# A change to a kernel

A Trainium2 kernel in Tile for eight cores. Each change is traced through the code before it is run; then its result is given, and at the end why.

## The inputs

From the reference program:

~~~python
D_MODEL = 1024
BATCH = 1
SEQ = 256
DEPTH = 2
N_HEADS = 8
HEAD_DIM = 64
V_HEAD_DIM = 2 * HEAD_DIM
ATTN_QK_W = N_HEADS * 2 * HEAD_DIM
ATTN_V_W = N_HEADS * V_HEAD_DIM
Q_BLOCK = 128
CONV_W = 1024
CONV_K = 3
NUM_BUCKETS = 32
MAX_DISTANCE = 128
FF_DENSE = 2816
N_EXPERTS = 8
TOP_K = 2
FF_EXPERT = 3584
RMS_EPS = 1e-6
IN_W = 2 * ATTN_QK_W + ATTN_V_W + 3 * CONV_W + 2 * D_MODEL
N_DENSE_LAYERS = (DEPTH + 1) // 2
N_MOE_LAYERS = DEPTH // 2
kernel_name = "hybrid_diffattn_shortconv_moe_trunk"
_drawn_inputs = setup_float32
def setup_float32(seed: int = 0) -> dict:
    key = jax.random.key(0)
    ks = jax.random.split(key, 17)
    f32 = jnp.float32
    nrm = lambda k, shape, s: (jax.random.normal(k, shape, f32) * s)
    x = jax.random.normal(ks[0], (BATCH, SEQ, D_MODEL), f32)
    rel_bias = nrm(ks[1], (NUM_BUCKETS, N_HEADS), 0.5)
    mix_norm_g = 1.0 + nrm(ks[2], (DEPTH, D_MODEL), 0.02)
    w_in = nrm(ks[3], (DEPTH, D_MODEL, IN_W), D_MODEL ** -0.5)
    lam_qk = nrm(ks[4], (DEPTH, 4, HEAD_DIM), 0.1)
    subln_g = 1.0 + nrm(ks[5], (DEPTH, V_HEAD_DIM), 0.02)
    conv_w = nrm(ks[6], (DEPTH, CONV_K, CONV_W), CONV_K ** -0.5)
    w_o_attn = nrm(ks[7], (DEPTH, ATTN_V_W, D_MODEL), ATTN_V_W ** -0.5)
    w_o_conv = nrm(ks[8], (DEPTH, CONV_W, D_MODEL), CONV_W ** -0.5)
    w_o = nrm(ks[9], (DEPTH, D_MODEL, D_MODEL), D_MODEL ** -0.5)
    ffn_norm_g = 1.0 + nrm(ks[10], (DEPTH, D_MODEL), 0.02)
    dense_w_gate_up = nrm(ks[11], (N_DENSE_LAYERS, D_MODEL, 2 * FF_DENSE), D_MODEL ** -0.5)
    dense_w_down = nrm(ks[12], (N_DENSE_LAYERS, FF_DENSE, D_MODEL), FF_DENSE ** -0.5)
    router_w = nrm(ks[13], (N_MOE_LAYERS, D_MODEL, N_EXPERTS), D_MODEL ** -0.5)
    expert_w_gate_up = nrm(ks[14], (N_MOE_LAYERS, N_EXPERTS, D_MODEL, 2 * FF_EXPERT), D_MODEL ** -0.5)
    expert_w_down = nrm(ks[15], (N_MOE_LAYERS, N_EXPERTS, FF_EXPERT, D_MODEL), FF_EXPERT ** -0.5)
    final_norm_g = 1.0 + nrm(ks[16], (D_MODEL,), 0.02)
    return {"x": x, "rel_bias": rel_bias, "mix_norm_g": mix_norm_g, "w_in": w_in,
            "lam_qk": lam_qk, "subln_g": subln_g, "conv_w": conv_w,
            "w_o_attn": w_o_attn, "w_o_conv": w_o_conv, "w_o": w_o,
            "ffn_norm_g": ffn_norm_g, "dense_w_gate_up": dense_w_gate_up,
            "dense_w_down": dense_w_down, "router_w": router_w,
            "expert_w_gate_up": expert_w_gate_up, "expert_w_down": expert_w_down,
            "final_norm_g": final_norm_g}
def setup_float32(seed=0):
    import zlib
    import numpy as np
    out = dict(_drawn_inputs(seed))
    spreads = {}
    factors = {}
    for name, (base, spread) in spreads.items():
        noise = np.random.default_rng([zlib.crc32(name.encode()), seed]).standard_normal(out[name].shape)
        drawn = base * np.exp(spread * noise) if base else spread * noise
        out[name] = __import__('jax').numpy.asarray(drawn.astype(out[name].dtype))
    for name, factor in factors.items():
        out[name] = (out[name] * factor).astype(out[name].dtype)
    return out
def setup_inputs():
    return {k: jnp.asarray(v).astype(jnp.bfloat16) for k, v in setup_float32(0).items()}
~~~

## The kernel

This version passes the check below. Parts that the changes do not touch are left out, as marked.

~~~python
import math
import numpy as np
import ml_dtypes
import concourse.bass as bass
import concourse.tile as tile
from concourse import mybir
BF = mybir.dt.bfloat16
F32 = mybir.dt.float32
H = mybir.dt.float16
I32 = mybir.dt.int32
U32 = mybir.dt.uint32
ALU = mybir.AluOpType
ACT = mybir.ActivationFunctionType
AX = mybir.AxisListType
CORES = ("core_a", "core_b", "hbm")
GROUPS = [list(range(8))]
EPS = 1e-6
FFD = 352
NCH = 14
CAP = 96
# ... lines 21 to 41 left out
def _consts():
    oh = np.zeros((33, 384), np.float32)
    for j in range(384):
        d = 255 - j
        if d >= 0:
            oh[_bucket(d), j] = 8.0
        else:
            oh[32, j] = -1e30
    return oh.astype(ml_dtypes.bfloat16)
def kernel(tc, ins, outs):
    nc = tc.nc
    out = outs[0]
    V, S, P, T = nc.vector, nc.scalar, nc.gpsimd, nc.tensor
# ... lines 55 to 67 left out
    es = ExitStack()
    with es:
        cp = es.enter_context(tc.sbuf_pool(name="cp", bufs=1))
        wp = es.enter_context(tc.sbuf_pool(name="wp", bufs=1))
        ring = es.enter_context(tc.sbuf_pool(name="ring", bufs=NRING))
        wk = es.enter_context(tc.sbuf_pool(name="wk", bufs=1))
        acc = es.enter_context(tc.psum_pool(name="acc", bufs=4))
# ... lines 75 to 82 stand in the diff
            if len(hist) >= OUTSTANDING:
                tc.add_manual_dep(
                    ins_.ins, hist[-OUTSTANDING].ins.name,
                    mybir.DependencyInfo(mybir.DependencyClass.Sync, mybir.DependencyReason.DATA),
                    reason="bounded load queue")
            hist.append(ins_)
            return ins_
        def pk(ap):
            return ap.rearrange("(p k) c -> p k c", k=8)
# ... lines 92 to 99 stand in the diff
            last = {}
            for i in list(nc.cur_bb.bb.instructions):
                if getattr(i, 'engine', None) not in (mybir.EngineType.PE, mybir.EngineType.DVE, mybir.EngineType.Activation):
                    continue
                p = last.get(i.engine)
                if p is not None:
                    tc.add_manual_dep(i, p.name, mybir.DependencyInfo(
                        mybir.DependencyClass.NoSync, mybir.DependencyReason.DATA), reason="program order")
# ... lines 108 to 113 stand in the diff
                T.matmul(wps[:], lhsT=wsrc[:, 0:128], rhs=wsrc[:], start=True, stop=True)
        warm(7)
        xt = cp.tile([128, 2, 1024], BF, name="xt")
# ... lines 117 to 134 stand in the diff
        V.memset(onesf[:], 1.0)
        w_in = {}
        def load_win(l):
            src = pk(ins["w_in"][l])
            for k in range(8):
                t = wtile()
                bulk(t[:], src[:, k, :])
                w_in[l, k] = t
        wo = {}
        def load_wo(l):
            for nm in ("w_o_conv", "w_o_attn", "w_o"):
                t = wtile()
                t3 = t[:].rearrange("p (k c) -> p k c", k=8)
# ... lines 148 to 153 stand in the diff
        gsrc = pk(ins["dense_w_gate_up"][0]).rearrange("p k (t c) -> p k t c", t=2)
        wgu = []
        for k in range(8):
            t = wtile()
            t3 = t[:, 0:2 * FFD].rearrange("p (t c) -> p t c", t=2)
            bulk(t3, gsrc[:, k, :, bass.ds(pid_sp * FFD, FFD)])
            wgu.append(t3)
        wdn = []
        dsrc = ins["dense_w_down"][0]
        for j in range(3):
# ... lines 164 to 166 left out
            wdn.append(t)
        iof = cp.tile([128, 264], F32, name="iof")
        nc.sync.dma_start(iof[:], iod[:, :])
        iota1, iota8, identf = iof[:, 0:128], iof[:, 128:136], iof[:, 136:264]
        gfb = cp.tile([128, 128], BF, name="gfb")
        nc.sync.dma_start(gfb[:], ins["final_norm_g"][:].unsqueeze(0).to_broadcast([128, 128]))
        wrt = cp.tile([128, 8, 8], BF, name="wrt")
        nc.sync.dma_start(wrt[:], pk(ins["router_w"][0]))
        load_win(1)
        load_wo(1)
        g32 = cp.tile([128, 4, 8], F32, name="g32")
        V.tensor_copy(g32[:], gsm[:])
        xT, xss = [], []
        for h in range(2):
            ps = aux.tile([128, 8, 128], BF, name="xtp", tag="aux")
            xv = xt[:, h, :].rearrange("t (p k) -> t k p", k=8)
            for k in range(8):
                T.transpose(ps[:, k, :], xv[:, k, :], identb)
            t = wk.tile([128, 8, 128], H, name=f"xa{h}", tag=f"xa{h}")
            for i in range(2):
# ... lines 187 to 192 stand in the diff
            xss.append(ss)
        def rb_(name, shape):
            return cp.tile(shape, H, name=name)
        zr = [rb_(f"zr{h}", [128, 8, 128]) for h in range(2)]
        cr = [rb_(f"cr{h}", [128, 8, 128]) for h in range(2)]
        ar = [rb_(f"ar{h}", [128, 8, 128]) for h in range(2)]
        mr = [rb_(f"mr{h}", [128, 8, 128]) for h in range(2)]
        pr = [rb_(f"pr{h}", [128, 8, 128]) for h in range(2)]
        fr = cp.tile([128, 8, 132], F32, name="fr")
        x1r = [[rb_(f"x1r{i}{h}", [128, 8, 128]) for h in range(2)] for i in range(2)]
        yr = x1r[1][0]
        shared = [t[:] for t in (*zr, *cr, *ar, *mr, *pr, fr, *x1r[0], *x1r[1])]
# ... lines 205 to 215 left out
        A2A = "R p S f -> S p R f"
        REMAP = "R (a b) f -> S (R a) b f"
        def sig(o, e):
            S.activation(e, e, ACT.Ln, bias=1.0)
            S.activation(o, e, ACT.Exp, scale=-1.0)
        def sq_of(xa, h):
            sq = wk.tile([128, 8, 128], H, name="sq", tag=f"sq{h}")
            V.tensor_tensor(sq[:], xa[:], xa[:], ALU.mult)
            return sq
        def rs_of(sq, h):
            ps = aux.tile([128, 128], F32, name="ssp", tag="aux")
            for k in range(8):
                T.matmul(ps[:], lhsT=ones, rhs=sq[:, k, :], start=(k == 0), stop=(k == 7))
            r = wk.tile([128, 128], F32, name="rs", tag=f"rs{h}")
            rsq(r[:], ps[:], 1.0 / 1024)
            return r
        qz = []
        for h in range(2):
            t = cp.tile([128, 2, 128], H, name=f"qz{h}")
            P.memset(t[:], 0.0)
            qz.append(t)
        def z_mm(pss, l, xa, h, k, m, first):
            T.matmul(pss[m // 4][:, m % 4, :], lhsT=w_in[l, k][:, m * 128:(m + 1) * 128], rhs=xa[h][:, k, :],
                     start=first, stop=(k == 7), skip_group_check=True)
        def z_out(pss, r, h):
            zs = wk.tile([128, 8, 128], H, name=f"zs{h}", tag=f"zs{h}")
            for i in range(2):
                V.tensor_tensor(zs[:, 4 * i:4 * i + 4, :], pss[i][:], r[:].unsqueeze(1).to_broadcast([128, 4, 128]), ALU.mult)
            xchg(zr[h][:], zs[:], A2A, a2a=True)
        st = {}
        def conv(l, h):
# ... lines 247 to 263 stand in the diff
            S.activation(g[:], zr[h][:, 6:8, :], ACT.Exp, scale=-1.0)
            sig(g[:], g[:])
            st[f"tg{h}"] = g
        def vt(h):
            ps = aux.tile([128, 128], H, name="vps", tag="aux")
            T.transpose(ps[:], zr[h][:, 2, :], ident)
            v = wk.tile([128, 128], H, name=f"v{h}", tag=f"v{h}")
            S.activation(v[:], ps[:], ACT.Copy)
            st[f"v{h}"] = v
        def at1(l, h):
            nk = 128 * (h + 1)
            sp = acc.tile([128, 2, 256], F32, name="sp", tag="acc")
            for m in range(2):
                T.matmul(sp[:, m, :nk], lhsT=ident, rhs=bias[:, 256 - nk:256], start=(m == 0), stop=False, skip_group_check=True)
            for m in range(2):
                V.tensor_copy(qz[h][64 * m:64 * m + 64, m, :], zr[h][64 * m:64 * m + 64, 0, :])
            for m in range(2):
                for kb in range(h + 1):
                    T.matmul(sp[:, m, kb * 128:(kb + 1) * 128], lhsT=qz[h][:, m, :],
                             rhs=zr[kb][:, 1, :], start=False, stop=True, skip_group_check=True)
            nmx = wk.tile([128, 2], F32, name="nmx", tag=f"nmx{h}")
            V.tensor_reduce(nmx[:], sp[:, :, :nk], AX.X, ALU.max)
            V.tensor_scalar(nmx[:], nmx[:], -0.125, None, ALU.mult)
            st["sp", h], st["nmx", h] = sp, nmx
        def at2(l, h):
            nk = 128 * (h + 1)
            sp, nmx = st["sp", h], st["nmx", h]
            pe = wk.tile([128, 2, 256], F32, name="pe", tag=f"pe{h}")
            sm = wk.tile([128, 2], F32, name="sm", tag=f"sm{h}")
            for m in (1, 0):
                S.activation(pe[:, m, :nk], sp[:, m, :nk], ACT.Exp, bias=nmx[:, m:m + 1], scale=0.125, accum_out=sm[:, m:m + 1])
            st["pe", h], st["sm", h] = pe, sm
        def at3(l, h):
            nk = 128 * (h + 1)
            pe, sm = st["pe", h], st["sm", h]
            rc = wk.tile([128, 2], F32, name="rc", tag=f"rc{h}")
            V.reciprocal(rc[:, 1:2], sm[:, 1:2])
            V.scalar_tensor_tensor(rc[:, 0:1], rc[:, 1:2], nlam[:, l:l + 1], sm[:, 0:1], ALU.mult, ALU.mult)
            w = wk.tile([128, 256], H, name="wd", tag=f"wd{h}")
            V.scalar_tensor_tensor(w[:, :nk], pe[:, 1, :nk], rc[:, 0:1], pe[:, 0, :nk], ALU.mult, ALU.add)
            wtp = aux.tile([128, 2, 128], H, name="wtp", tag="aux")
            for kb in range(h + 1):
                T.transpose(wtp[:, kb, :], w[:, kb * 128:(kb + 1) * 128], ident)
            wT = wk.tile([128, 2, 128], H, name="wT", tag=f"wT{h}")
            V.tensor_copy(wT[:, :h + 1, :], wtp[:, :h + 1, :])
# ... lines 309 to 314 stand in the diff
            V.tensor_scalar(dg[:], ident, e0[:], None, ALU.mult)
            osq = wk.tile([128, 128], H, name="osq", tag=f"osq{h}")
            S.activation(osq[:], op[:, 0, :], ACT.Square)
# ... lines 318 to 324 stand in the diff
            S.activation(orr[:], oss[:], ACT.Ln, scale=1.0 / 128)
            S.activation(orr[:], orr[:], ACT.Exp, scale=-0.5)
            a = wk.tile([128, 128], H, name=f"a{h}", tag=f"a{h}")
            V.scalar_tensor_tensor(a[:], op[:, 0, :], smf[:, 6 + l:7 + l], orr[:], ALU.mult, ALU.mult)
            xchg(ar[h][:], a[:], REMAP, sizes={"b": 8})
        def oconv_mm(l, h):
            cps = aux.tile([128, 128], F32, name="cps", tag="aux")
            for k in range(8):
                T.matmul(cps[:], lhsT=wo["w_o_conv", l][:, k, :], rhs=cr[h][:, k, :], start=(k == 0), stop=(k == 7))
            st["cps", h] = cps
        def oconv_v(h):
            mc = wk.tile([128, 128], F32, name=f"mc{h}", tag=f"mc{h}")
            V.tensor_tensor(mc[:], st["cps", h][:], st[f"tg{h}"][:, 1, :], ALU.mult)
            st["mc", h] = mc
        def oattn(l, h):
# ... lines 340 to 345 stand in the diff
            V.tensor_tensor(mb[:], ma[:], st["mc", h][:], ALU.add)
            xchg(mr[h][:], mb[:], REMAP, sizes={"b": 8})
        def add_res(ps, h, dst, nm):
            xb = wk.tile([128, 128], H, name=f"xb{h}", tag=f"xb{h}")
            V.tensor_tensor(xb[:], ps[:], xres[h][:], ALU.add)
            xchg(dst[h][:], xb[:], REMAP, sizes={"b": 8})
            xn = cp.tile([128, 128], F32, name=f"{nm}{h}")
            V.tensor_tensor(xn[:], ps[:], xres[h][:], ALU.add)
            xres[h] = xn
        def oproj(l, h, dst):
            ops = aux.tile([128, 128], F32, name="ops", tag="aux")
            for k in range(8):
                T.matmul(ops[:], lhsT=wo["w_o", l][:, k, :], rhs=mr[h][:, k, :], start=(k == 0), stop=(k == 7))
            add_res(ops, h, dst, f"xn{l}")
        def fold_gu(ks):
            for k in ks:
                f = wgu[k].bitcast(H)
                V.tensor_scalar(f, wgu[k], g32[:, 2, k:k + 1], None, ALU.mult)
                wgu[k] = f
        def fold_in(ks):
            for k in ks:
                f = w_in[1, k][:].bitcast(H)
# ... lines 368 to 403 stand in the diff
            sq = sq_of(xa[h], h)
            gps = []
            for j in range(3):
                n = min(128, FFD - 128 * j)
                gp = acc.tile([128, 2, 256], F32, name="gp", tag="acc")
                gps.append(gp)
                for t in range(2):
                    for k in range(8):
                        T.matmul(gp[:n, t, :128], lhsT=wgu[k][:, t, 128 * j:128 * j + n], rhs=xa[h][:, k, :],
                                 start=(k == 0), stop=(k == 7), skip_group_check=True)
# ... lines 414 to 423 stand in the diff
                th = wk.tile([128, 128], F32, name="th", tag=f"th{j}")
                S.activation(th[:n], gs[:n, 0, :], ACT.Exp, scale=-1.0)
# ... lines 426 to 436 stand in the diff
            dps = [acc.tile([128, 4, 128], F32, name="dps", tag="acc") for _ in range(2)]
            for j in range(3):
                n = min(128, FFD - 128 * j)
                for m in range(8):
                    T.matmul(dps[m // 4][:, m % 4, :], lhsT=wdn[j][:n, m * 128:m * 128 + 128], rhs=hid[:n, j, :],
                             start=(j == 0 and m % 4 == 0), stop=(j == 2), skip_group_check=True)
            V.tensor_copy(pb[:, 0:4, :], dps[0][:])
            S.activation(pb[:, 4:8, :], dps[1][:], ACT.Copy)
            xchg(pr[h][:], pb[:], A2A, a2a=True)
        def ffn_sum(h, dst):
            sps = aux.tile([128, 128], F32, name="sps", tag="aux")
            for k in range(8):
# ... lines 449 to 456 stand in the diff
        S.dma_start(smr[:, 0:6].rearrange("p (a b) -> p a b", a=6), ins["conv_w"][:, :, :].rearrange("l k (c o) -> c (l k) o", o=1))
        S.dma_start(smr[:, 6:8].rearrange("p (a b) -> p a b", a=2), ins["subln_g"][:, :].rearrange("l (c o) -> c l o", o=1))
        r0 = []
        dgx = []
        for h in range(2):
            d = wk.tile([128, 128], F32, name="dgx", tag=f"dgx{h}")
            V.tensor_scalar(d[:], ident, xss[h][:], None, ALU.mult)
            dgx.append(d)
        smf = cp.tile([128, 8], F32, name="smf")
        V.tensor_copy(smf[:], smr[:, 0:8])
        for l in range(2):
            V.tensor_scalar(smf[:, 6 + l:7 + l], smf[:, 6 + l:7 + l], 1.0 - lam_init[l], None, ALU.mult)
# ... lines 469 to 473 left out
        V.tensor_reduce(lsm[:], lpr[:].rearrange("p a b c -> p (a b) c"), AX.X, ALU.add)
        lex = cp.tile([1, 4], F32, name="lex")
        S.activation(lex[:], lsm[:], ACT.Exp)
        lam1 = cp.tile([1, 2], F32, name="lam1")
        for l in range(2):
            V.tensor_tensor(lam1[:, l:l + 1], lex[:, 2 * l + 1:2 * l + 2], lex[:, 2 * l:2 * l + 1], ALU.subtract)
            V.tensor_scalar(lam1[:, l:l + 1], lam1[:, l:l + 1], -lam_init[l], None, ALU.add)
        onef = cp.tile([1, 128], F32, name="onef")
        V.memset(onef[:], 1.0)
        for k, zh in ((0, 0), (1, 0), (0, 1), (2, 0), (3, 0), (1, 1), (4, 0), (2, 1),
                      (5, 0), (6, 0), (3, 1), (7, 0), (4, 1), (5, 1), (6, 1), (7, 1)):
            for m in range(8):
                z_mm(zp[zh], 0, xT, zh, k, m, k == 0 and m % 4 == 0)
            if (k, zh) == (3, 0):
                for h in range(2):
                    ps = aux.tile([128, 128], F32, name="ssp", tag="aux")
                    T.matmul(ps[:], lhsT=onesf[:], rhs=dgx[h][:], start=True, stop=True)
# ... lines 491 to 506 stand in the diff
                nlam = cp.tile([128, 2], F32, name="nlam")
                V.tensor_copy(nlam[:], lps[:, 0:2])
            if (k, zh) in ((7, 0), (7, 1)):
                z_out(zp[zh], r0[zh], zh)
        xres = []
        for h in range(2):
            ps = aux.tile([128, 128], BF, name="xrp", tag="aux")
            T.transpose(ps[:], xr[:, h, :], identb)
            t = cp.tile([128, 128], F32, name=f"xres{h}")
            V.tensor_copy(t[:], ps[:])
            xres.append(t)
# ... lines 518 to 532 stand in the diff
            for m in range(8):
                for k in range(8):
                    z_mm(pss, 1, x1r[1], h, k, m, k == 0)
                if m == 1:
                    r = rs_of(sq, h)
# ... lines 538 to 544 stand in the diff
        def wr_prep(i):
            if i == 0:
# ... lines 547 to 552 stand in the diff
        egu = pk(ins["expert_w_gate_up"][0, 0])
        edn = ins["expert_w_down"][0, 0].rearrange("(c j p) d -> c p j d", j=2, p=128)
        def load_chunk(c):
            g_, u_, d_ = [], [], []
            for hf in range(2):
                for lst, off in ((g_, 0), (u_, 3584)):
                    t = wtile()
                    t3 = t[:].rearrange("p (k c) -> p k c", k=4)
                    bulk(t3, egu[:, 4 * hf:4 * hf + 4, off + 256 * c:off + 256 * c + 256])
                    lst.append(t3)
            for hf in range(2):
                t = wtile()
                bulk(t[:], edn[c][:, hf, :])
                d_.append(t)
            return g_, u_, d_
        for c in range(NCH):
            g_, u_, d_ = load_chunk(c)
# ... lines 570 to 575 stand in the diff
            lg = aux.tile([128, 16], F32, name="lg", tag="aux")
            for k in range(8):
                T.matmul(lg[:], lhsT=xa[h][:, k, :], rhs=wr2[:, k, :], start=(k == 0), stop=(k == 7))
            tp = acc.tile([128, 8, 128], H, name="tp", tag="acc")
            for k in range(8):
                T.transpose(tp[:, k, :], xa[h][:, k, :], ident)
            l0 = wk.tile([128, 8], F32, name="l0", tag="l0")
            V.tensor_copy(l0[:], lg[:, 8:16])
            lo = wk.tile([128, 8], F32, name="lo", tag="lo")
            V.tensor_tensor(lo[:], lg[:, 0:8], l0[:], ALU.add)
            mx = wk.tile([128, 8], F32, name="mx", tag=f"mx{h}")
            mi = wk.tile([128, 8], U32, name="mi", tag="mi")
            V.max_with_indices(mx[:], mi[:], lo[:])
            ix = wk.tile([128, 2], F32, name="ix", tag=f"ix{h}")
            V.tensor_copy(ix[:], mi[:, 0:2])
            s2 = wk.tile([128, 8], F32, name="s2", tag=f"s2{h}")
            V.tensor_scalar(s2[:], iota8, ix[:, 1:2], None, ALU.is_equal)
# ... lines 593 to 607 stand in the diff
            T.matmul(pp[:], lhsT=utri, rhs=sl[:], start=(h == 0), stop=True)
            p1 = cp.tile([128, 8], F32, name=f"pos{h}")
            V.scalar_tensor_tensor(p1[:], pp[:], 1.0, sl[:], ALU.add, ALU.mult)
            pos1.append(p1)
# ... lines 612 to 625 stand in the diff
            for k in range(4):
# ... lines 627 to 636 stand in the diff
            mx, (ix, s2), rt = mxs[h], ixs[h], rts[h]
            df = wk.tile([128, 1], F32, name="df", tag="df")
            V.tensor_tensor(df[:], mx[:, 0:1], mx[:, 1:2], ALU.subtract)
            V.tensor_tensor(df[:], df[:], rt[:], ALU.mult)
            th = wk.tile([128, 1], F32, name="gth", tag="gth")
            S.activation(th[:], df[:], ACT.Exp, scale=-1.0)
            gg = wk.tile([128, 2], F32, name="gg", tag="gg")
            V.tensor_scalar(gg[:, 0:1], th[:], 1.0, None, ALU.add)
            V.reciprocal(gg[:, 0:1], gg[:, 0:1])
            V.tensor_tensor(gg[:, 1:2], th[:], gg[:, 0:1], ALU.mult)
# ... lines 647 to 649 left out
            V.tensor_scalar(c1[:], iota8, ix[:, 0:1], gg[:, 0:1], ALU.is_equal, ALU.mult)
            V.tensor_tensor(c[:], c[:], c1[:], ALU.add)
            cw.append(c)
        sds = []
        def st_v(h, e0):
            for e in range(4):
                d = wk.tile([128, CAP], H, name="sd", tag="sd", bufs=4)
                V.tensor_scalar(d[:], iota1[:, :CAP], pos1[h][:, e0 + e:e0 + e + 1], cw[h][:, e0 + e:e0 + e + 1], ALU.is_equal, ALU.mult)
                sds.append(d)
        def st_t(h, e0):
            tp = aux.tile([128, 4, 128], H, name="stp", tag="aux")
            for e in range(4):
                T.transpose(tp[:CAP, e, :], sds.pop(0)[:], ident)
            S.activation(ST[:CAP, h, e0:e0 + 4, :], tp[:CAP], ACT.Copy)
        def xtok(h):
            ps = aux.tile([128, 128], F32, name="xkp", tag="aux")
            T.transpose(ps[:], xres[h][:], identf)
            t = cp.tile([128, 128], F32, name=f"xtk{h}")
            V.tensor_copy(t[:], ps[:])
            xtk.append(t)
# ... lines 670 to 672 left out
        def count():
            ps = aux.tile([128, 8], F32, name="cnt", tag="aux")
            for h in range(2):
                T.matmul(ps[:], lhsT=ones, rhs=sel[h][:], start=(h == 0), stop=(h == 1))
            mxc = wk.tile([128, 1], F32, name="mxc", tag="mxc")
            V.tensor_reduce(mxc[:], ps[:], AX.X, ALU.max)
            V.tensor_scalar(flag[:], mxc[0:1, :], float(CAP), None, ALU.is_gt)
        def fill(c):
# ... lines 681 to 691 left out
            elif c == 11:
                V.memset(fs[:, 130:132], 0.0)
                for h in range(2):
                    w_ = cp.tile([128, 2], F32, name=f"ow{h}")
                    V.tensor_copy(w_[:, 0:1], pos1[h][:, bass.ds(pid_v, 1)])
                    V.tensor_copy(w_[:, 1:2], cw[h][:, bass.ds(pid_v, 1)])
                    V.tensor_scalar(w_[:, 0:1], w_[:, 0:1], float(CAP), w_[:, 1:2], ALU.is_gt, ALU.mult)
                    ow.append(w_)
        yps = [aux.tile([128, 512], F32, name=f"yp{i}", tag="aux") for i in range(2)]
        hids = {}
        def down(c):
            for jj in range(2):
                for i in range(2):
                    T.matmul(yps[i][:CAP], lhsT=hids[c][:, jj, :], rhs=wd[c][jj][:, 512 * i:512 * i + 512],
                             start=(c == 0 and jj == 0), stop=(c == NCH - 1 and jj == 1))
        for c in range(NCH):
            gp = acc.tile([128, 2, 2, 128], F32, name="gp", tag="acc")
            for t, w in ((0, wg), (1, wu)):
                for jj in range(2):
                    for k in range(8):
                        T.matmul(gp[:, t, jj, :CAP], lhsT=w[c][k // 4][:, k % 4, jj * 128:jj * 128 + 128], rhs=he[:, k, :],
                                 start=(k == 0), stop=(k == 7), skip_group_check=True)
            th = wk.tile([128, 2, CAP], F32, name="eth", tag=f"pe{c % 2}")
            S.activation(th[:], gp[:, 0, :, :CAP], ACT.Exp, scale=-1.0)
            sig(th[:], th[:])
            t1 = wk.tile([128, 2, CAP], F32, name="et1", tag=f"sq{c % 2}")
            V.tensor_tensor(t1[:], th[:], gp[:, 0, :, :CAP], ALU.mult)
            hd = wk.tile([128, 2, CAP], H, name="hd", tag="hd", bufs=4)
            V.tensor_tensor(hd[:], t1[:], gp[:, 1, :, :CAP], ALU.mult)
            hids[c] = hd
            if c >= 2:
                down(c - 2)
# ... lines 724 to 729 stand in the diff
        xchg(yr[:CAP], ys[:CAP], A2A, a2a=True)
# ... lines 731 to 737 stand in the diff
                t = wk.tile([128, 8, 128], H, name="hx", tag=f"xa{h}")
                V.tensor_tensor(t[:], xa[h][:], r[:].unsqueeze(1).to_broadcast([128, 8, 128]), ALU.mult)
                V.tensor_tensor(t[:], t[:], g32[:, 3, :].unsqueeze(2).to_broadcast([128, 8, 128]), ALU.mult)
                hx.append(t)
            yo = [[acc.tile([128, 512], F32, name="yo", tag="acc") for _ in range(2)] for _ in range(2)]
            for c in range(NCH):
                (g_, u_, d_) = load_chunk(c)
                for jj in range(2):
                    gp = aux.tile([128, 2, 256], F32, name="go", tag="aux")
                    for t, w in ((0, g_), (1, u_)):
                        for h in range(2):
                            for k in range(8):
                                T.matmul(gp[:, t, 128 * h:128 * h + 128], lhsT=w[k // 4][:, k % 4, jj * 128:jj * 128 + 128],
                                         rhs=hx[h][:, k, :], start=(k == 0), stop=(k == 7), skip_group_check=True)
                    th = wk.tile([128, 256], F32, name="oth", tag="pe0")
                    S.activation(th[:], gp[:, 0, :], ACT.Exp, scale=-1.0)
                    sig(th[:], th[:])
                    V.tensor_tensor(th[:], th[:], gp[:, 0, :], ALU.mult)
                    hd = wk.tile([128, 2, 128], H, name="ohd", tag="hd", bufs=4)
                    V.tensor_tensor(hd[:].rearrange("p a b -> p (a b)"), th[:], gp[:, 1, :], ALU.mult)
                    for h in range(2):
                        for i in range(2):
                            T.matmul(yo[h][i][:], lhsT=hd[:, h, :], rhs=d_[jj][:, 512 * i:512 * i + 512],
                                     start=(c == 0 and jj == 0), stop=(c == NCH - 1 and jj == 1))
            for h in range(2):
                yw = wk.tile([128, 8, 128], H, name="yw", tag=f"sq{h}")
# ... lines 764 to 767 left out
            for h in range(2):
                ps = aux.tile([128, 128], F32, name="ops2", tag="aux")
                for k in range(8):
                    T.matmul(ps[:], lhsT=ident, rhs=pr[h][:, k, :], start=(k == 0), stop=(k == 7))
                V.tensor_tensor(xtk[h][:], ps[:], xtk[h][:], ALU.add)
        for h in range(2):
            ps = acc.tile([128, 128], F32, name="fps", tag="acc")
            for e in range(8):
                T.matmul(ps[:], lhsT=ST[:CAP, h, e, :], rhs=yr[:CAP, e, :], start=(e == 0), stop=(e == 7))
            xf = wk.tile([128, 128], F32, name="xf", tag=f"xf{h}")
            V.tensor_tensor(xf[:], ps[:], xtk[h][:], ALU.add)
            V.tensor_tensor(fs[:, 64 * h:64 * h + 64].bitcast(H), xf[:], gfb[:], ALU.mult)
            junk = wk.tile([128, 128], H, name="junk", tag="junk")
# ... lines 781 to 792 stand in the diff
~~~

## The check

Each version is built for the chip and then run in the instruction-level simulator with its race detector on. The run must end, and the outputs must be finite and agree with the reference within bounds. A version can fail by a data race, a semaphore race, a deadlock, NaN or inf, wrong values, a read of memory that it has not written, or a refusal by the build. The simulator fills memory that was never written with NaN and refuses most reads of bytes that still belong to an earlier tile. Tile gives a tile its slot at its first write; tiles of one tag take their slots in the order in which the code first writes them, while other ready work may be reordered; a deadlock over slots is found when the kernel is built. The race detector takes semaphore waits and drains, with what follows from them, as order. Queue order serves between TensorE's matmuls and transposes, except in the row-tile case below; on another engine it does not order a compute instruction's write after an earlier compute instruction's read, whatever the distance. It also counts as data races, when nothing orders them, two engines on one PSUM bank and 32-partition quadrant, reads included; two matmuls from different row tiles of one tiling mode into one bank and quadrant; and two Pool instructions in which different Q7 cores both read or both write the same 16 partitions, the cores being counted from each operand's start partition. A wait on an engine's compute instruction covers its earlier compute instructions. Most reads of SBUF or PSUM bytes last written under another tensor's name are refused, padding included.

## Change 1, to the kernel above

~~~diff
--- before.py
+++ after.py
@@ -75,8 +75,6 @@
         aux = es.enter_context(tc.psum_pool(name="aux", bufs=3))
         dum = es.enter_context(tc.psum_pool(name="dum", bufs=1))
         dp = es.enter_context(tc.tile_pool(name="dp", bufs=1, space=bass.MemoryType.DRAM))
-        pid_sp = nc.sync.partition_id()
-        pid_v = V.partition_id()
         hist = []
         def bulk(o, i):
             ins_ = nc.sync.dma_start(o, i)
@@ -92,8 +90,6 @@
         def rsq(o, i, scale):
             S.activation(o, i, ACT.Ln, scale=scale, bias=epst[:i.shape[0]])
             S.activation(o, o, ACT.Exp, scale=-0.5)
-        epst = cp.tile([128, 1], F32, name="epst")
-        V.memset(epst[:], EPS)
         def wtile():
             return ring.tile([128, 1024], BF, name="wt", tag="wt")
         def pin():
@@ -108,6 +104,8 @@
                 last[i.engine] = i
         wsrc = cp.tile([128, 512], H, name="wsrc")
         V.memset(wsrc[:], 0.5)
+        epst = cp.tile([128, 1], F32, name="epst")
+        V.memset(epst[:], EPS)
         wps = dum.tile([128, 512], F32, name="wps")
         def warm(n):
             for _ in range(n):
@@ -117,18 +115,18 @@
         xsrc = ins["x"][0].rearrange("(h p) d -> p h d", p=128)
         for h in range(2):
             bulk(xt[:, h, :], xsrc[:, h, :])
+        gsm = cp.tile([128, 4, 8], BF, name="gsm")
         cst = cp.tile([128, 384], H, name="cst")
         S.dma_start(cst[:], cdram[:, 0:384])
         ident, ones, utri = cst[:, 0:128], cst[:, 128:256], cst[:, 256:384]
-        gsm = cp.tile([128, 4, 8], BF, name="gsm")
         S.dma_start(gsm[:, 0:2, :], ins["mix_norm_g"].rearrange("l (p k) -> p l k", k=8))
-        S.dma_start(gsm[:, 2:4, :], ins["ffn_norm_g"].rearrange("l (p k) -> p l k", k=8))
-        S.preload_act_table_set("natural_log_exp_and_others")
         rb = cp.tile([33, 1], BF, name="rb")
         V.memset(rb[:], 1.0)
         S.dma_start(rb[0:32, :], ins["rel_bias"][:, :])
         oh = cp.tile([33, 384], BF, name="oh")
         S.dma_start(oh[:], ohd[:, :])
+        S.dma_start(gsm[:, 2:4, :], ins["ffn_norm_g"].rearrange("l (p k) -> p l k", k=8))
+        S.preload_act_table_set("natural_log_exp_and_others")
         identb = cp.tile([128, 128], BF, name="identb")
         V.tensor_copy(identb[:], ident)
         onesf = cp.tile([128, 128], F32, name="onesf")
@@ -148,6 +146,7 @@
                 bulk(t3, pk(ins[nm][l]))
                 wo[nm, l] = t3
         load_win(0)
+        pid_sp = nc.sync.partition_id()
         xr = cp.tile([128, 2, 128], BF, name="xr")
         nc.sync.dma_start(xr[:], xsrc[:, :, bass.ds(pid_sp * 128, 128)])
         load_wo(0)
@@ -187,6 +186,18 @@
                 V.tensor_tensor(t[:, 4 * i:4 * i + 4, :], ps[:, 4 * i:4 * i + 4, :],
                                 g32[:, 0, 4 * i:4 * i + 4].unsqueeze(2).to_broadcast([128, 4, 128]), ALU.mult)
             xT.append(t)
+            if h == 0:
+                rbb = cp.tile([33, 128], BF, name="rbb")
+                V.tensor_copy(rbb[:], rb[:].to_broadcast([33, 128]))
+                bps = aux.tile([128, 512], F32, name="bps", tag="aux")
+                T.matmul(bps[:, :384], lhsT=rbb[:], rhs=oh[:], start=True, stop=True)
+                brow = cp.tile([128, 384], BF, name="brow")
+                V.tensor_copy(brow[:], bps[:, :384])
+                bdr = dp.tile([128, 384], BF, name="bdr")
+                nc.sync.dma_start(bdr[:, :], brow[:])
+                bias = cp.tile([128, 256], BF, name="bias")
+                skew = bdr[:, :].flatten()[127:127 + 128 * 383].rearrange("(p c) -> p c", c=383)[:, 0:256]
+                nc.sync.dma_start(bias[:], skew)
             ss = wk.tile([128, 1], F32, name=f"xss{h}")
             jk = wk.tile([128, 1024], H, name="xsq", tag="sq0")
             S.activation(jk[:], xt[:, h, :], ACT.Square, accum_out=ss[:])
@@ -247,17 +258,20 @@
             z = zr[h]
             u = wk.tile([128, 130], F32, name=f"u{h}", tag=f"u{h}")
             if h == 0:
-                V.memset(u[:, 0:2], 0.0)
+                P.memset(u[:, 0:2], 0.0)
             else:
-                V.tensor_copy(u[:, 0:2], st["u0"][:, 128:130])
-            V.tensor_tensor(u[:, 2:130], z[:, 3, :], z[:, 5, :], ALU.mult)
+                P.tensor_copy(u[:, 0:2], st["u0"][:, 128:130])
+            P.tensor_tensor(u[:, 2:130], z[:, 3, :], z[:, 5, :], ALU.mult)
             st[f"u{h}"] = u
             y = wk.tile([128, 128], F32, name=f"cy{h}", tag=f"cy{h}")
-            V.tensor_scalar(y[:], u[:, 2:130], smf[:, 3 * l + 2:3 * l + 3], None, ALU.mult)
-            V.scalar_tensor_tensor(y[:], u[:, 1:129], smf[:, 3 * l + 1:3 * l + 2], y[:], ALU.mult, ALU.add)
-            V.scalar_tensor_tensor(y[:], u[:, 0:128], smf[:, 3 * l:3 * l + 1], y[:], ALU.mult, ALU.add)
+            y1 = wk.tile([128, 128], F32, name=f"cz{h}", tag=f"cz{h}")
+            P.tensor_scalar(y[:], u[:, 2:130], smf[:, 3 * l + 2:3 * l + 3], None, ALU.mult)
+            P.tensor_scalar(y1[:], u[:, 1:129], smf[:, 3 * l + 1:3 * l + 2], None, ALU.mult)
+            P.tensor_tensor(y[:], y[:], y1[:], ALU.add)
+            P.tensor_scalar(y1[:], u[:, 0:128], smf[:, 3 * l:3 * l + 1], None, ALU.mult)
+            P.tensor_tensor(y[:], y[:], y1[:], ALU.add)
             cs = wk.tile([128, 128], H, name=f"cs{h}", tag=f"cs{h}")
-            V.tensor_tensor(cs[:], y[:], z[:, 4, :], ALU.mult)
+            P.tensor_tensor(cs[:], y[:], z[:, 4, :], ALU.mult)
             xchg(cr[h][:], cs[:], REMAP, sizes={"b": 8})
         def gates(h):
             g = wk.tile([128, 2, 128], F32, name=f"tg{h}", tag=f"tg{h}")
@@ -309,6 +323,9 @@
             op = acc.tile([128, 2, 128], F32, name="op", tag="acc")
             for kb in range(h + 1):
                 T.matmul(op[:, 0, :], lhsT=st[f"v{kb}"][:], rhs=wT[:, kb, :], start=(kb == 0), stop=(kb == h))
+            st["op", h] = op
+        def at3b(h):
+            sm, op = st["sm", h], st["op", h]
             e0 = wk.tile([128, 1], F32, name="e0", tag=f"e0{h}")
             V.scalar_tensor_tensor(e0[:], sm[:, 0:1], 128 * EPS, sm[:, 0:1], ALU.mult, ALU.mult)
             dg = wk.tile([128, 128], H, name="dg", tag=f"dg{h}")
@@ -318,7 +335,7 @@
             oss = aux.tile([128, 128], F32, name="oss", tag="aux")
             T.matmul(oss[:], lhsT=ones, rhs=dg[:], start=True, stop=False)
             T.matmul(oss[:], lhsT=ones, rhs=osq[:], start=False, stop=True)
-            st["op", h], st["oss", h] = op, oss
+            st["oss", h] = oss
         def at4(l, h):
             op, oss = st["op", h], st["oss", h]
             orr = wk.tile([128, 128], F32, name="orr", tag=f"orr{h}")
@@ -340,6 +357,9 @@
             aps = aux.tile([128, 128], F32, name="aps", tag="aux")
             for k in range(8):
                 T.matmul(aps[:], lhsT=wo["w_o_attn", l][:, k, :], rhs=ar[h][:, k, :], start=(k == 0), stop=(k == 7))
+            st["aps", h] = aps
+        def oattn_v(l, h):
+            aps = st["aps", h]
             ma = wk.tile([128, 128], F32, name=f"ma{h}", tag=f"ma{h}")
             V.tensor_tensor(ma[:], aps[:], st[f"tg{h}"][:, 0, :], ALU.mult)
             mb = wk.tile([128, 128], H, name=f"mb{h}", tag=f"mb{h}")
@@ -368,36 +388,39 @@
                 V.tensor_scalar(f, w_in[1, k][:], g32[:, 1, k:k + 1], None, ALU.mult)
                 w_in[1, k] = f
         def mix_a(l):
+            conv(l, 0)
             at1(l, 0)
             at2(l, 0)
             vt(0)
             if l == 0:
-                warm(5)
-            conv(l, 0)
+                warm(3)
         def mix_b(l, fill=lambda i: None):
             at3(l, 0)
             at1(l, 1)
+            conv(l, 1)
+            at3b(0)
+            at2(l, 1)
             at4(l, 0)
-            at2(l, 1)
             vt(1)
-            warm(2)
-            conv(l, 1)
             gates(0)
-            oconv_mm(l, 0)
             warm(2)
             at3(l, 1)
+            oconv_mm(l, 0)
+            at3b(1)
             oconv_v(0)
+            oattn(l, 0)
             at4(l, 1)
-            oattn(l, 0)
+            oattn_v(l, 0)
             gates(1)
             oconv_mm(l, 1)
             oconv_v(1)
             fill(0)
-            warm(4)
+            warm(3)
             oattn(l, 1)
+            oattn_v(l, 1)
             fill(1)
             oproj(l, 0, x1r[0])
-            warm(5)
+            warm(4)
             oproj(l, 1, x1r[0])
             warm(4)
         def ffn_up(xa, h):
@@ -414,10 +437,9 @@
                 if j == 0:
                     r = rs_of(sq, h)
             return gps, r
-        def ffn_act(gps, r, h):
-            hid = wk.tile([128, 3, 128], H, name=f"hid{h}", tag=f"hid{h}")
-            ths, t1s = [], []
-            for j in range(3):
+        ths, t1s = {}, {}
+        def ffn_act(gps, r, h, js):
+            for j in js:
                 n = min(128, FFD - 128 * j)
                 gs = wk.tile([128, 2, 128], F32, name="gs", tag=("pe0", "pe1", "gs2")[j])
                 V.tensor_tensor(gs[:n], gps[j][:n, :, :128], r[:n].unsqueeze(1).to_broadcast([n, 2, 128]), ALU.mult)
@@ -426,11 +448,12 @@
                 sig(th[:n], th[:n])
                 t1 = wk.tile([128, 128], F32, name="t1", tag=f"t1{j}")
                 V.tensor_tensor(t1[:n], gs[:n, 0, :], gs[:n, 1, :], ALU.mult)
-                ths.append(th)
-                t1s.append(t1)
+                ths[h, j], t1s[h, j] = th, t1
+        def ffn_hid(h):
+            hid = wk.tile([128, 3, 128], H, name=f"hid{h}", tag=f"hid{h}")
             for j in range(3):
                 n = min(128, FFD - 128 * j)
-                V.tensor_tensor(hid[:n, j, :], t1s[j][:n], ths[j][:n], ALU.mult)
+                V.tensor_tensor(hid[:n, j, :], t1s[h, j][:n], ths[h, j][:n], ALU.mult)
             return hid
         def ffn_down(hid, h):
             pb = wk.tile([128, 8, 128], H, name=f"pb{h}", tag=f"zs{h}")
@@ -449,8 +472,6 @@
                 T.matmul(sps[:], lhsT=ident, rhs=pr[h][:, k, :], start=(k == 0), stop=(k == 7))
             add_res(sps, h, dst, "xf")
         zp = [[acc.tile([128, 4, 128], F32, name=f"zp{i}", tag="acc") for i in range(2)] for _ in range(2)]
-        rbb = cp.tile([33, 128], BF, name="rbb")
-        V.tensor_copy(rbb[:], rb[:].to_broadcast([33, 128]))
         lqb = cp.tile([1, 2, 4, 64], BF, name="lqb")
         S.dma_start(lqb[:], ins["lam_qk"][:, :, :].unsqueeze(0))
         smr = cp.tile([128, 16], BF, name="smr")
@@ -491,16 +512,6 @@
                     r = wk.tile([128, 128], F32, name="rs", tag=f"rs{h}")
                     rsq(r[:], ps[:], 1.0 / 1024)
                     r0.append(r)
-            if (k, zh) == (4, 0):
-                bps = aux.tile([128, 512], F32, name="bps", tag="aux")
-                T.matmul(bps[:, :384], lhsT=rbb[:], rhs=oh[:], start=True, stop=True)
-                brow = cp.tile([128, 384], BF, name="brow")
-                V.tensor_copy(brow[:], bps[:, :384])
-                bdr = dp.tile([128, 384], BF, name="bdr")
-                nc.sync.dma_start(bdr[:, :], brow[:])
-                bias = cp.tile([128, 256], BF, name="bias")
-                skew = bdr[:, :].flatten()[127:127 + 128 * 383].rearrange("(p c) -> p c", c=383)[:, 0:256]
-                nc.sync.dma_start(bias[:], skew)
             if (k, zh) == (5, 0):
                 lps = aux.tile([128, 512], F32, name="lps", tag="aux")
                 T.matmul(lps[:, 0:2], lhsT=onef[:], rhs=lam1[:], start=True, stop=True)
@@ -518,15 +529,19 @@
         mix_a(0)
         mix_b(0, lambda i: fold_gu(range(4)) if i == 0 else fold_gu(range(4, 8)))
         g0 = ffn_up(x1r[0], 0)
-        hid0 = ffn_act(*g0, 0)
-        fold_in(range(0, 3))
+        ffn_act(*g0, 0, range(3))
+        hid0 = ffn_hid(0)
+        g1 = ffn_up(x1r[0], 1)
+        ffn_act(*g1, 1, range(2))
         ffn_down(hid0, 0)
-        g1 = ffn_up(x1r[0], 1)
-        hid1 = ffn_act(*g1, 1)
+        ffn_act(*g1, 1, range(2, 3))
+        hid1 = ffn_hid(1)
+        ffn_down(hid1, 1)
         ffn_sum(0, x1r[1])
-        ffn_down(hid1, 1)
-        warm(4)
-        fold_in(range(3, 8))
+        fold_in(range(0, 4))
+        warm(2)
+        ffn_sum(1, x1r[1])
+        fold_in(range(4, 8))
         def z1(h, mid=None):
             sq = sq_of(x1r[1][h], h)
             pss = [acc.tile([128, 4, 128], F32, name=f"zp{i}", tag="acc") for i in range(2)]
@@ -538,7 +553,7 @@
                 if m == 3 and mid:
                     mid()
             z_out(pss, r, h)
-        z1(0, lambda: ffn_sum(1, x1r[1]))
+        z1(0)
         z1(1, lambda: mix_a(1))
         wrf = cp.tile([128, 8, 8], F32, name="wrf")
         wr2 = cp.tile([128, 8, 16], BF, name="wr2")
@@ -547,6 +562,7 @@
                 V.tensor_tensor(wrf[:], wrt[:], g32[:, 3, :].unsqueeze(2).to_broadcast([128, 8, 8]), ALU.mult)
                 V.tensor_copy(wr2[:, :, 0:8], wrf[:])
                 V.tensor_tensor(wr2[:, :, 8:16], wrf[:], wr2[:, :, 0:8], ALU.subtract)
+                st["pid"] = V.partition_id()
         mix_b(1, wr_prep)
         xa = x1r[0]
         wg, wu, wd = [], [], []
@@ -570,6 +586,7 @@
             wg.append(g_)
             wu.append(u_)
             wd.append(d_)
+        pid_v = st["pid"]
         htok, sel, cw, pos1, D = [], [], [], [], []
         lgs, tps, mxs, ixs, rts = [], [], [], [], []
         for h in range(2):
@@ -593,15 +610,17 @@
             sl = cp.tile([128, 8], H, name=f"sel{h}")
             V.scalar_tensor_tensor(sl[:], iota8, ix[:, 0:1], s2[:], ALU.is_equal, ALU.add)
             sel.append(sl)
-            ss = wk.tile([128, 1], F32, name="tss", tag="tss")
-            jk = wk.tile([128, 1024], H, name="tsq", tag="sq0")
+            ht = cp.tile([128, 8, 128], H, name=f"ht{h}")
+            if h == 0:
+                S.activation(ht[:, 0:4, :], tp[:, 0:4, :], ACT.Copy)
+            ss = wk.tile([128, 1], F32, name="tss", tag=f"tss{h}")
+            jk = wk.tile([128, 1024], H, name="tsq", tag=f"sq{h}")
             S.activation(jk[:], tp[:].rearrange("p a b -> p (a b)"), ACT.Square, accum_out=ss[:])
             rt = wk.tile([128, 1], F32, name="rt", tag=f"rt{h}")
             rsq(rt[:], ss[:], 1.0 / 1024)
-            ht = cp.tile([128, 8, 128], H, name=f"ht{h}")
-            S.activation(ht[:, 0:4, :], tp[:, 0:4, :], ACT.Copy, scale=rt[:])
-            if h == 0:
-                S.activation(ht[:, 4:8, :], tp[:, 4:8, :], ACT.Copy, scale=rt[:])
+            if h == 1:
+                S.activation(ht[:, 0:4, :], tp[:, 0:4, :], ACT.Copy)
+            V.tensor_copy(ht[:, 4:8, :], tp[:, 4:8, :])
             pp = aux.tile([128, 8], F32, name="pp", tag="aux")
             if h == 1:
                 T.matmul(pp[:], lhsT=ones, rhs=sel[0][:], start=True, stop=False)
@@ -612,14 +631,13 @@
             pe_ = wk.tile([128, 1], F32, name="pe_", tag="pe_")
             V.tensor_copy(pe_[:], p1[:, bass.ds(pid_v, 1)])
             d = cp.tile([128, CAP], H, name=f"D{h}")
-            V.tensor_scalar(d[:], iota1[:, :CAP], pe_[:], None, ALU.is_equal)
+            V.tensor_scalar(d[:], iota1[:, :CAP], pe_[:], rt[:], ALU.is_equal, ALU.mult)
             D.append(d)
-            if h == 1:
-                V.tensor_scalar(ht[:, 4:8, :], tp[:, 4:8, :], rt[:], None, ALU.mult)
             htok.append(ht)
             mxs.append(mx)
             ixs.append((ix, s2))
             rts.append(rt)
+            warm(2)
         he = cp.tile([128, 8, CAP], H, name="he")
         for i in range(2):
             gps = acc.tile([128, 4, 128], F32, name="gps", tag="acc")
@@ -627,10 +645,11 @@
                 for h in range(2):
                     T.matmul(gps[:, k, :CAP], lhsT=htok[h][:, 4 * i + k, :], rhs=D[h][:], start=(h == 0), stop=(h == 1), skip_group_check=True)
             if i == 0:
-                for k in range(4):
-                    S.activation(he[:, k, :], gps[:, k, :CAP], ACT.Copy, scale=g32[:, 3, k:k + 1])
+                V.tensor_tensor(he[:, 0:4, :], gps[:, :, :CAP], g32[:, 3, 0:4].unsqueeze(2).to_broadcast([128, 4, CAP]), ALU.mult)
             else:
-                V.tensor_tensor(he[:, 4:8, :], gps[:, :, :CAP], g32[:, 3, 4:8].unsqueeze(2).to_broadcast([128, 4, CAP]), ALU.mult)
+                for k in range(2):
+                    S.activation(he[:, 4 + k, :], gps[:, k, :CAP], ACT.Copy, scale=g32[:, 3, 4 + k:5 + k])
+                V.tensor_tensor(he[:, 6:8, :], gps[:, 2:4, :CAP], g32[:, 3, 6:8].unsqueeze(2).to_broadcast([128, 2, CAP]), ALU.mult)
         ST = cp.tile([128, 2, 8, 128], H, name="ST")
         xtk = []
         def gates2(h):
@@ -724,6 +743,7 @@
             fill(c)
         down(NCH - 2)
         down(NCH - 1)
+        warm(8)
         ys = wk.tile([128, 8, 128], H, name="ys", tag="zs0")
         V.tensor_copy(ys[:CAP, 0:4, :], yps[0][:CAP].rearrange("p (a b) -> p a b", a=4))
         S.activation(ys[:CAP, 4:8, :], yps[1][:CAP].rearrange("p (a b) -> p a b", a=4), ACT.Copy)
@@ -731,7 +751,7 @@
         pin()
         del hist[:]
         over = nc.values_load(flag[0:1, 0:1], min_val=0, max_val=1)
-        with tc.If(over > 0):
+        with tc.If(over > 0, preferred_fallthrough_block=False):
             hx = []
             for h in range(2):
                 r = rs_of(sq_of(xa[h], h), h)
@@ -781,12 +801,12 @@
             S.activation(junk[:], xf[:], ACT.Square, accum_out=fs[:, 128 + h:129 + h])
         xchg(fr[:], fs[:], "R p f -> S p R f")
         odst = out[0].rearrange("(h p) (r f) -> h p r f", p=128, f=128)
+        ss = wk.tile([128, 2], F32, name="fss", tag="fss")
+        V.tensor_reduce(ss[:], fr[:, :, 128:130].rearrange("p r h -> p h r"), AX.X, ALU.add)
+        rr = wk.tile([128, 2], F32, name="frr", tag="frr")
+        rsq(rr[:], ss[:], 1.0 / 1024)
         for h in range(2):
-            ss = wk.tile([128, 1], F32, name="fss", tag=f"fss{h}")
-            V.tensor_reduce(ss[:], fr[:, :, 128 + h], AX.X, ALU.add)
-            rr = wk.tile([128, 1], F32, name="frr", tag=f"frr{h}")
-            rsq(rr[:], ss[:], 1.0 / 1024)
             ob = wk.tile([128, 8, 128], BF, name="ob", tag=f"zs{h}")
-            V.tensor_scalar(ob[:], fr[:, :, 64 * h:64 * h + 64].bitcast(H), rr[:], None, ALU.mult)
-            nc.sync.dma_start(odst[h], ob[:])
+            V.tensor_scalar(ob[:], fr[:, :, 64 * h:64 * h + 64].bitcast(H), rr[:, h:h + 1], None, ALU.mult)
+            (nc.sync if h == 0 else S).dma_start(odst[h], ob[:])
         pin()
~~~

### Trace

1. The hunks, in the diff's order.
   - `pid_sp`, `pid_v`: the `partition_id()` calls leave the top. `pid_sp` returns after `load_win(0)`, `pid_v` as `st["pid"]` in `wr_prep(0)`.
   - `epst`: memset moved after `wsrc`.
   - `gsm` tile earlier; its second DMA and the table preload later, on the ACT queue.
   - Bias chain (`rbb`, `bps`, `brow`, `bdr`, `bias`): moved into the `xtp` loop at h=0; aux tag.
   - `conv`: VectorE to Pool, new tile `cz{h}` of 512 B per partition.
   - `at3` split into `at3`/`at3b`; `oattn` into `oattn`/`oattn_v`; `mix_a`, `mix_b` reordered; acc and aux tags.
   - `ffn_act` split by j with `ffn_hid`; the dense sequence and `fold_in` reordered; `z1(0)` loses its `mid`.
   - Router: `ht` unscaled, `D` carries `rt`; tags `tss{h}`, `sq{h}`; `warm(2)`.
   - `he`: VectorE and ScalarE halves redistributed.
   - `warm(8)`; `tc.If` takes `preferred_fallthrough_block=False`.
   - Tail: one [128,2] reduce and `rsq`; the second output DMA is on ACT.

2. Is any moved name used too early? The first printed use of `pid_sp` is `xsrc[:, :, bass.ds(pid_sp * 128, 128)]`, two lines after its new place. `pid_v = st["pid"]` follows `mix_b(1, wr_prep)`, where `fill(0)` runs `wr_prep(0)`; its uses are `p1[:, bass.ds(pid_v, 1)]` and `fill(11)`, both later. `epst` is read only inside `rsq`, whose first call is in the z loop at (3, 0). `g32` copies all of `gsm` after both DMAs into it. The names hold.

3. Bias chain. `rb` is memset over 33 rows, then 32 rows are loaded; `oh` is loaded whole; both stand before the h loop. `rbb` is written before `T.matmul(bps[:, :384], lhsT=rbb[:], rhs=oh[:], ...)`. `bdr` receives 384 full columns on 128 rows. The skew starts at 127 and its last element is 127 + 127·383 + 255 = 49023, under 49152. Aux order is xtp0, bps, xtp1, then ssp. With three slots, the first ssp needs xtp0 free, and its last VectorE read is earlier. No cycle.

4. Pool conv: legality. None is in PSUM, which Pool cannot touch by the Trainium skill's PSUM page. `smf` is finished by VectorE before `mix_a(0)`. Could different Q7 cores serve the same partitions? Every operand starts at partition 0 and spans 128, so core k has 16k..16k+15 in each instruction. Free shifts `u[:, 1:129]` and `u[:, 0:128]` stay within a partition.

5. Pool conv: ordering. `y1` is written, read by the first add, written again and read again. Queue order does not give that second write its order against the earlier read. These are ordinary accesses of pool tiles, with no critical section, so Tile's tracking of WAR and RAW covers them. The writes reach `u[:,0:2]` and `u[:,2:130]`, so all 130 columns exist before the shifted reads. For h=1 the head comes from `st["u0"][:, 128:130]`, and conv(l,0) precedes conv(l,1) in both layers. At l=1 tag `u0` reopens after conv(0,1) read it.

6. Can a peer overwrite `zr` while Pool still reads it? All z reads in `conv` precede or are the write of `cs`, because `cs` needs `y` from `u`. The peer's layer-1 `zr` write follows its `oconv_mm` on `cr`, which includes this core's `cs`, then mr, x1r and pr. So the read causally precedes the write. The body of `xchg` is left out; its arguments and destinations are unchanged.

7. Could the new Pool order wait in a circle? At l=1, `z1(1, lambda: mix_a(1))` puts conv(1,0) ahead of `z_out` for h=1. Conv(1,0) needs only `zr[0]`, sent in `z1(0)`. Conv(l,1) needs `zr[1]`, whose `z_out` is earlier than `mix_b`. If `xchg` is issued on Pool, it therefore never sits behind a wait for itself.

8. acc slots (4), in layer 0. zp takes s1..s4. Then sp0=s1, op0=s2 (zp[0] is read by `z_out`), sp1=s3, op1=s4 (zp[1] is likewise read). In `mix_b`, `at3(0)` writes op0 before `at1(1)` writes sp1. gp for h=0 takes s1,s2,s3: sp0, op0 and sp1 are last read by at2(0), at4(0), at2(1). gp for h=1 takes s4,s1,s2: op1 is done at at4(1), and s1,s2 after `ffn_act(*g0, 0, range(3))`.

9. Then `ffn_act(*g1, 1, range(2))` frees s4 and s1. `ffn_down(hid0, 0)` opens two: s3 (gp0 j=2, read) and s4. Next, j=2 frees s2, and `ffn_down(hid1, 1)` takes s1 and s2. `z1(0)` takes s3,s4 after the first dps copies; `z1(1)` takes s1,s2; the inner `mix_a(1)` sp0 takes s3, freed by `z_out` of h=0. Every releasing read is earlier in the pinned order, so no circle.

10. aux slots (3) in `mix_b`: vps0=a, wtp0=b, oss0=c, vps1=a, wtp1=b, cps0=c, oss1=a, aps0=b, cps1=c, aps1=a, ops=b.
   - cps0 needs oss0, last read in `at4(l, 0)`, earlier.
   - oss1 needs vps1, copied in `vt(1)`, earlier.
   - aps0 needs wtp1, copied in `at3(l, 1)`, earlier.
   - cps1 needs cps0, read by `oconv_v(0)`, earlier; aps1 needs oss1, read in `at4(l, 1)`, earlier.
   - In code order at most two are unread together, cps0 and oss1, then oss1 and aps0, and all close.

11. Split functions. `at3b(h)` takes `st["op", h]` set by `at3` and `sm` set by `at2`; `at4` uses `oss` from `at3b`. Order (at3 0, at3b 0, at4 0) and (at3 1, at3b 1, at4 1) hold. `vt(1)` precedes `at3(l, 1)`, which reads both v tiles. `gates(0)` precedes `oconv_v(0)` and `oattn_v(l, 0)`; `mc` exists before `oattn_v`.

12. SBUF tags in the dense stage. Are h=0 `th{j}` and `t1{j}` overwritten before use? `hid0 = ffn_hid(0)` reads them before `ffn_act(*g1, 1, ...)`. The h=1 values for j=0,1 survive `ffn_down(hid0, 0)`, which uses `zs0` only. `gs` in pe0, pe1, gs2 is consumed inside its own j pass. `fold_in` covers 0..3 and 4..7, all before `z1(0)`. `ffn_sum(1, ...)` precedes `z1(1)`, so `x1r[1][1]` is sent before it is read.

13. Router. Formerly ht was x·rt and D was a 0/1 selector; now ht=x and D = (iota==pos)·rt. The product over tokens is identical in exact arithmetic. An fp16 copy of fp16 `tp` is exact, and rt is rounded to fp16 once, a relative error near 2^-11. `pe_` and `rt` are both fp32, and two pointer scalars in one instruction must have the same dtype. For both h, ht[0:4] and ht[4:8] are written before the gather.

14. Does `tp` meet two engines in one bank? ScalarE reads halves and the square, and VectorE reads tp[4:8]. These are accesses of a single tile, and Tile serializes same-bank accesses of two engines. `tsq` in `sq1` is 2048 B, the size already held by `sq{h}`. The `gps` reads by ScalarE (k 0,1) and VectorE (2:4) are serialized likewise; he columns 0..3, 4..5, 6..7 are all covered, with gains g32[:,3,0:4], 4, 5 and 6:8.

15. Remaining hunks. `warm` writes only the never-read `wps` in its own bank; TensorE order serves there. The If argument names block placement; the printed code does not show what the builder does with it. Tail: `fr[:, :, 128:130]` as p h r reduced over r gives [128,2], columns h=0,1 in step with `rr[:, h:h+1]`. The ACT queue may issue a plain DMA, and `ob` is written by VectorE first.

16. Space grows by 1 KiB for cz0/cz1 plus small columns; the total cannot be formed. The riskiest new access is Pool's read of `zr` against the next layer's remote write, closed by the send of `cs` through `xchg(cr[h][:], cs[:], ...)`. Second are the three aux slots, closed in step 10. No fault was found, so a pass is forecast; the residue is the unseen `xchg` and the If argument.

Verdict before the run: it passes the check (chance of passing: 86 in 100).

### Result

The version passed the check.

## Why change 1 passed

A near version deadlocked:

~~~text
concourse.bass_interp.DeadlockException: Deadlock detected!
Tile dps_876 (needed by I-881, InstMatmult from kernel.py::464) is waiting for a slot of tag 'acc' of pool 'acc' (bufs=4); all of that tag's slots are held by dps_875, gp_811, gp_840, gp_857.
[cut]
~~~

From that version to this one:

~~~diff
--- before.py
+++ after.py
@@ -438,8 +438,7 @@
                     r = rs_of(sq, h)
             return gps, r
-        def ffn_act(gps, r, h):
-            hid = wk.tile([128, 3, 128], H, name=f"hid{h}", tag=f"hid{h}")
-            ths, t1s = [], []
-            for j in range(3):
+        ths, t1s = {}, {}
+        def ffn_act(gps, r, h, js):
+            for j in js:
                 n = min(128, FFD - 128 * j)
                 gs = wk.tile([128, 2, 128], F32, name="gs", tag=("pe0", "pe1", "gs2")[j])
@@ -450,9 +449,10 @@
                 t1 = wk.tile([128, 128], F32, name="t1", tag=f"t1{j}")
                 V.tensor_tensor(t1[:n], gs[:n, 0, :], gs[:n, 1, :], ALU.mult)
-                ths.append(th)
-                t1s.append(t1)
+                ths[h, j], t1s[h, j] = th, t1
+        def ffn_hid(h):
+            hid = wk.tile([128, 3, 128], H, name=f"hid{h}", tag=f"hid{h}")
             for j in range(3):
                 n = min(128, FFD - 128 * j)
-                V.tensor_tensor(hid[:n, j, :], t1s[j][:n], ths[j][:n], ALU.mult)
+                V.tensor_tensor(hid[:n, j, :], t1s[h, j][:n], ths[h, j][:n], ALU.mult)
             return hid
         def ffn_down(hid, h):
@@ -530,8 +530,11 @@
         mix_b(0, lambda i: fold_gu(range(4)) if i == 0 else fold_gu(range(4, 8)))
         g0 = ffn_up(x1r[0], 0)
-        hid0 = ffn_act(*g0, 0)
+        ffn_act(*g0, 0, range(3))
+        hid0 = ffn_hid(0)
         g1 = ffn_up(x1r[0], 1)
+        ffn_act(*g1, 1, range(2))
         ffn_down(hid0, 0)
-        hid1 = ffn_act(*g1, 1)
+        ffn_act(*g1, 1, range(2, 3))
+        hid1 = ffn_hid(1)
         ffn_down(hid1, 1)
         ffn_sum(0, x1r[1])
~~~

The tightest place is the four `acc` slots in the dense stage. `g1 = ffn_up(x1r[0], 1)` leaves three unread `gp` tiles, and `ffn_down(hid0, 0)` needs two `dps` tiles: five for `bufs=4`. The line that keeps it right is `ffn_act(*g1, 1, range(2))` before `ffn_down(hid0, 0)`: VectorE reads `gp` j=0 and j=1 first, so only j=2 is still unread and three slots can be free.

The near version ran `ffn_down(hid0, 0)` before any `ffn_act` on `g1`. Its message names the holders: `dps_875` and three `gp` tiles, with `dps_876` waiting. By the printed code the circle is this. The j=0, m=4 matmul is the first write of the second `dps`, so PE stops there. The first `dps` is finished only at j=2, later on PE. `V.tensor_copy(pb[:, 0:4, :], dps[0][:])` waits for it, and the VectorE reads that would free a `gp` come after that copy, in the program order that `pin` fixes. That a slot is given at first write is stated by the check; that a tile keeps it while reads of it are still to come is what the message shows, with three `gp` tiles holding slots before their reads. The kernel before change 1 called `ffn_down(hid0, 0)` before `ffn_up(x1r[0], 1)`, so no `gp` of h=1 existed then.

On a chip. No chip run of this version is shown, and a pass in the simulator leaves that open.

The trace in hindsight. The forecast was right. Steps 8 and 9 decided it: step 9 placed the early `ffn_act` before the two `dps` tiles and found the freed slots. One assignment in step 9 is false: "`z1(1)` takes s1,s2; the inner `mix_a(1)` sp0 takes s3". `mid()` runs after m=3 and the second `pss` is first written at m=4, so under its own numbering `sp0` gets s2 and that `pss` gets s3. It still closes. Step 16 named the `zr` read as riskiest; the near version failed over `acc`. Steps 6 and 7 rested partly on the unprinted `xchg` body, and step 15 left the `tc.If` argument open; the pass settles those for the simulator only.

To carry over. When a group of PSUM tiles is now written before a stage that opens its own tiles of the same tag, count the live tiles of the tag against `bufs` in first-write order. Check that the reads that free a slot stand, in pinned engine order, before any instruction that waits for that slot.
